# A change to a kernel

A Trainium2 kernel in raw Bass. Each change is traced through the code before it is run; then its result is given, and at the end why.

## The inputs

From the reference program:

~~~python
D_MODEL = 1024
BATCH = 1
SEQ = 512
DEPTH = 2
N_POOL_LAYERS = DEPTH // 2
N_ATTN_LAYERS = DEPTH - N_POOL_LAYERS
POOL_WINDOWS = (2, 4, 8, 16)
N_POOL_GROUPS = len(POOL_WINDOWS)
POOL_GROUP_DIM = D_MODEL // N_POOL_GROUPS
BRANCHES = ((128, 1), (512, 4), (2048, 16))
N_BRANCHES = len(BRANCHES)
HEAD_DIM = 64
N_HEADS = D_MODEL // HEAD_DIM
D_ATTN = N_HEADS * HEAD_DIM
ATTN_BLOCK = 128
D_FF = 2816
CONV_WIDTH = 3
EPS = 1e-6
ADA_SCALE = 0.5
CHUNK = 64
HEAD_DIM_2 = 128
MIX_WIDTH = D_MODEL
RET_WIDTH = MIX_WIDTH // 2
SB_WIDTH = MIX_WIDTH - RET_WIDTH
N_RET_HEADS = RET_WIDTH // HEAD_DIM_2
N_SB_HEADS = SB_WIDTH // HEAD_DIM_2
D_FF_2 = ((8 * D_MODEL // 3 + 255) // 256) * 256
SB_BLOCK = 128
ROPE_BASE = 10000.0
IN_WIDTHS = (RET_WIDTH, RET_WIDTH, RET_WIDTH, RET_WIDTH, SB_WIDTH, SB_WIDTH, SB_WIDTH)
IN_WIDTH = sum(IN_WIDTHS)
IN_SPLITS = tuple(int(c) for c in np.cumsum(IN_WIDTHS)[:-1])
_drawn_inputs = setup_inputs
def setup_inputs(seed=0):
    out = dict(first_inputs(seed))
    for name, value in second_inputs(seed + 1).items():
        if name != "x":
            out[name + "_2"] = value
    return out
def setup_inputs(seed=0):
    import zlib
    import numpy as np
    out = dict(_drawn_inputs(seed))
    spreads = {}
    factors = {'kv_norm_g': 4.282,
     'kv_ada_b': 5.988,
     'ffn_conv_b': 6.619,
     'ret_norm_g_2': 5.876,
     'sb_norm_g_2': 3.352,
     'norm2_g_2': 3.292,
     'final_g_2': 2.865}
    for name, (base, spread) in spreads.items():
        noise = np.random.default_rng([zlib.crc32(name.encode()), seed]).standard_normal(out[name].shape)
        drawn = base * np.exp(spread * noise) if base else spread * noise
        out[name] = __import__('jax').numpy.asarray(drawn.astype(out[name].dtype))
    for name, factor in factors.items():
        out[name] = (out[name] * factor).astype(out[name].dtype)
    return out
~~~

## The kernel

This version passes the check below. Parts that the changes do not touch are left out, as marked.

~~~python
import math
import numpy as np
import concourse.bass as bass
from concourse import mybir
F32 = mybir.dt.float32
F32R = mybir.dt.float32r
ALU = mybir.AluOpType
ACT = mybir.ActivationFunctionType
AX_X = mybir.AxisListType.X
D, S, F, KC, FC, HC = 1024, 512, 2816, 8, 22, 11
NEG = -1.0e30
EPS = 1e-6
SLOT = 2048
WSLOT = HC * 128
GRP = 5
PAIR_TILES = [("w_kv", 0, "k"), ("w_kv", 1, "k"), ("w_kv", 2, "k"), ("w_kv", 0, "v"), ("attn_w_q", 0, "q"),
              ("attn_w_q", 1, "q"), ("attn_w_q", 2, "q"), ("w_kv", 1, "v"), ("w_kv", 2, "v")]
HEADS = [(kind, x) for x in range(4) for kind in "sr"]
HEAD_TILES = {"r": (("k", 4), ("q", 0), ("v", 8), ("g", 12)), "s": (("k", 20), ("q", 16), ("v", 24))}
def plan():
    def ada(name, layer, first, blocks):
        return [("ada", first + i, [(name, layer, 0, KC, b, 1) for b in blocks[i:i + 2]])
                for i in range(0, len(blocks), 2)]
    def pairs(tiles):
        return [("main", None, tiles[i:i + 2]) for i in range(0, len(tiles), 2)]
    def mix(main, side, n=1):
        out, side = [], list(side)
        for m in main:
            out.append(m)
            out += side[:n]
            side = side[n:]
        return out, side
    def square(name, layer, blocks):
        return [(name, layer, 0, KC, n, 1) for n in blocks]
    def ffn(gate, up, down, layer):
        out = []
        for half in range(2):
            for j in range(half * HC, half * HC + HC):
                out.append(("main", None, [(gate[0], layer, 0, KC, gate[1] + j, 1),
                                           (up[0], layer, 0, KC, up[1] + j, 1)]))
            out += [("main", None, [(down, layer, half * HC, HC, n, 1)]) for n in range(8)]
        return out
    units = []
    shift, scale = ada("ada_w", 0, 0, list(range(8))), ada("ada_w", 0, 8, list(range(8, 16)))
    for i in range(4):
# ... lines 46 to 57 stand in the diff
        for name, g, what in PAIR_TILES:
            qkv.append((name, 0 if what == "q" else None, 0, KC, (24 if what == "v" else 0) + 8 * g + p, 1))
    units += pairs(qkv)
    units += pairs(square("attn_w_o", 0, range(8)))
    units += ffn(("ffn_w_up", 0), ("ffn_w_up", FC), "ffn_w_down", 1)
    for l in range(2):
        w = []
        for kind, x in HEADS:
            w += square("w_in_2", l, [b + x for _, b in HEAD_TILES[kind]])
        units += pairs(w)
        units += pairs(square("w_out_2", l, range(8)))
        units += ffn(("w_gate_2", 0), ("w_up_2", 0), "w_down_2", l)
    return units
def words(tile):
    return tile[3] * tile[5] * 128
COLS = [("ada_b", 96), ("kv_ada_b", 16), ("norm1_g", 16), ("norm2_g", 16), ("pool_scale", 8),
        ("kv_norm_g", 8), ("final_g", 8), ("norm1_g_2", 16), ("norm2_g_2", 16), ("final_g_2", 8),
        ("ret_norm_g_2", 8), ("sb_norm_g_2", 8), ("ffn_conv_w", 132), ("ffn_conv_b", 44)]
COL = {}
NCOL = 0
for _n, _k in COLS:
    COL[_n] = NCOL
    NCOL += _k
def slopes():
    def pow2(m):
        start = 2.0 ** (-(2.0 ** -(math.log2(m) - 3)))
        return [start ** (i + 1) for i in range(m)]
    s = np.asarray(pow2(32) + pow2(64)[0::2][:16], dtype=np.float32)
    return (-np.sort(-s)).reshape(3, 16)
def tables():
    p = np.arange(128)[:, None]
    q = np.arange(128)[None, :]
    base = np.zeros((128, 576), np.float32)
    base[:, 0:128] = p == q
    base[:, 128:256] = -(p > q).astype(np.float32)
    base[:, 256:384] = -1.0
    base[:, 384:512] = p < q
# ... lines 95 to 115 left out
UNITS = plan()
# ... lines 117 to 120 left out
TILES = [(u, j) for u, unit in enumerate(UNITS) if unit[0] != "ada" for j in range(len(unit[2]))]
# ... lines 122 to 124 left out
SLOTS = [n % 6 if n < 20 else n % 3 for n in range(sum(1 for u in UNITS if u[0] == "ada"))]
# ... lines 126 to 151 left out
def banks():
# ... lines 153 to 171 left out
    place(halves(14, 1, "norm1") + list(range(FFN0, FFN0 + 3)), (0, 1, 2, 3, 4, 5, 7, 6, 0, 1))
    for t in range(FFN0 + 3, ATT0 - 3):
        take(t)
    place(halves(ATT0 - 3, 2, "norm2") + list(range(ATT0, ATT0 + 3)), (5, 6, 0, 1, 5, 6, 7, 2, 3, 4))
# ... lines 176 to 181 left out
    place(halves(FFN1 - 3, 3, "norm3") + list(range(FFN1, FFN1 + 3)), (0, 1, 2, 3, 4, 5, 7, 6, 0, 1))
    for t in range(FFN1 + 3, IN0):
        take(t)
    for first, out, ffn, end in ((IN0, OUT0, FFN2, IN1), (IN1, OUT1, FFN3, NTILE)):
# ... lines 186 to 189 left out
        for t in range(out + 3, ffn):
            take(t, (2, 4, 5, 6, 7))
        for t in range(ffn, min(end, NTILE - 2)):
# ... lines 193 to 220 left out
    def wait_ge(self, sem, value):
        if value > self.met.get(id(sem), 0):
            self.engine.wait_ge(sem, value)
            self.met[id(sem)] = value
class Core:
    def __init__(self, nc, stream, cd, colsd, xt, basd, attd, retd, out):
# ... lines 227 to 239 left out
        self.BAS, self.ONE128 = at("BAS", 107584, 576), at("ONES", 109888, 128)
        self.PS = [nc.alloc_psum_tensor(f"PS{i}", [128, 512], F32) for i in range(8)]
# ... lines 242 to 292 left out
        self.ONES = self.ONE128[:, :]
# ... lines 294 to 299 left out
        self.mix = [sem(f"mix{i}") for i in range(5)]
# ... lines 301 to 304 left out
        self.kon, self.cond, self.ada, self.gain = sem("kon"), sem("cond"), sem("ada"), sem("gain")
        self.hi, self.lod, self.mm = sem("hi"), sem("lod"), sem("mm")
# ... lines 307 to 321 left out
        self.t0, self.t1, self.t2, self.fac, self.xs = (sem(n) for n in ("t0", "t1", "t2", "fac", "xs"))
# ... lines 323 to 338 left out
    def mod(self, first, n=8):
# ... lines 340 to 342 left out
    def whole(self, t):
# ... lines 344 to 346 left out
        if UNITS[u][0] == "mix":
            return self.MIX[n][:, o:o + words(UNITS[u][2][j])], self.mix[n], 16
# ... lines 349 to 375 left out
def pe_program(c):
    nc, q = c.nc, Queue(c.nc.tensor)
    PS = c.PS
# ... lines 379 to 382 left out
    def mm(out, weights, moving, start, stop):
        return nc.tensor.matmul(out, weights, moving, start=start, stop=stop, skip_group_check=True)
# ... lines 385 to 412 left out
    def group(t0, inputs, freed, order=tuple(range(8)), split=4, hook=None):
# ... lines 414 to 434 left out
    def norm(v, b):
# ... lines 436 to 438 left out
        mm(PS[b][:, :], c.ONES, c.SS[:, :], True, False)
        q.wait_ge(c.sq, SQN[v] + 8)
        mm(PS[b][:, :], c.ONES, c.squared(v, 7)[:, :], False, True).then_inc(c.nmm, 1)
        free[b] = (c.nln, NORMN[v] + 1)
    def half_norm(v, b, part):
        q.wait_ge(c.ssum, SUMN[v] + added(v, 6, part))
        vacate(b)
        mm(PS[b][:, 0:256], c.ONES, part_of(c.SS, 0, part), True, False)
        q.wait_ge(c.sq, SQN[v] + nth(v, 7, part))
        mm(PS[b][:, 0:256], c.ONES, part_of(c.squared(v, 7), 0, part), False, True).then_inc(c.nmm, 1)
        free[b] = (c.nln, NORMN[v] + 1 + part)
    def halves(t, H, L, v, bank, first, order=None):
# ... lines 451 to 456 left out
                q.wait_ge(*c.low(t + x))
                vacate(b)
                for k in order:
                    if (part, x, k) == (1, 0, order[4]):
                        half_norm(v, bank, 0)
                    ins = three(PS[b][:, 0:256], t + x, 128 * k, part_of(H, k, part), part_of(L, k, part), k == order[0],
                                k == order[-1])
                ins.then_inc(c.mm if part else c.half, 1)
                free[b] = (c.res, first + nth(v, 8 - m + x, part))
    def entry(t0, H, L, ready, v, bank, freed):
        def some(x, part, k):
            if k == part == 0:
                q.wait_ge(*c.low(t0 + x))
                vacate(BANK[t0 + x])
            q.wait_ge(*ready(part, k))
            return three(PS[BANK[t0 + x]][:, 256 * part:256 * part + 256], t0 + x, 128 * k, part_of(H, k, part),
                         part_of(L, k, part), k == part == 0, part == 1 and k == 7)
        for x in range(2):
            for k in range(4):
                some(x, 0, k)
        half_norm(v, bank, 1)
        for x, blocks in ((0, (4,)), (1, (4,)), (2, range(5))):
            for k in blocks:
                some(x, 0, k)
        for k in range(5, 8):
            for x in range(3):
                some(x, 0, k)
        for k in range(4):
            for x in range(3):
                some(x, 1, k)
        for x in range(3):
            for k in range(4, 8):
                ins = some(x, 1, k)
            ins.then_inc(c.mm, 1)
            free[BANK[t0 + x]] = freed[x]
    def normed(a):
# ... lines 493 to 505 stand in the diff
        w, sem, value = c.whole(t)
        q.wait_ge(sem, value)
        for j in range(2):
            k = 2 * t + j
            q.wait_ge(*mixed_in(k))
            for x in range(GRP):
                if k == 0:
                    vacate(x)
                o = 128 * (GRP * j + x)
                ins = mm(PS[x][:, :], w[:, o:o + 128], chunk(c.HF, k), k == 0, k == 7)
        ins.then_inc(c.mm, 1)
    for x in range(GRP):
        free[x] = (c.pu, x + 1)
    for n in range(3):
        plain(POOL_IN[n], c.HF, mixed_in, (c.pu, POOLED.index(n) + 1))
    for e, g in enumerate(GROUPS):
        for d in range(2):
            b = BANK["grp", d, g]
            w, sem, value = c.whole(POOL_GRP[d])
            q.wait_ge(sem, value)
            vacate(b)
            for i in range(2):
                n = 2 * g + i
                q.wait_ge(c.p3, POOLED.index(n) + 1)
                ins = mm(PS[b][:, :], w[:, 128 * n:128 * n + 128], chunk(c.PM, n), i == 0, i == 1)
            ins.then_inc(c.mm, 1)
            free[b] = (c.gol, 2 * e + d + 1)
    late_first = [2 * g + d for g in GROUPS for d in range(2)]
    for n in range(5):
        gemm(9 + n, c.H1H, c.H1L, lambda k: (c.gol, late_first.index(k) + 1), (c.res, RES["pool"] + n + 1),
             order=late_first)
    halves(14, c.H1H, c.H1L, 1, BANK["norm1"], RES["pool"], late_first)
    def ffn(f, t0, ready, scaled, mid=None):
        def freed(j, up):
            if up:
                return (c.gm, 22 * f + j + 1)
            return (c.yc, 22 * f + j + 1) if f < 2 else (c.sa, 22 * (f - 2) + j + 1)
        if scaled:
            v, bank = scaled
            entry(t0, c.H1H, c.H1L, normed(f + 1), v, bank, [freed(0, False), freed(0, True), freed(1, False)])
        for half in range(2):
            for jj in range(HC):
                j = half * HC + jj
                for up in range(2):
                    t = t0 + 30 * half + 2 * jj + up
                    if scaled and t < t0 + 3:
                        continue
                    gemm(t, c.H1H, c.H1L, ready, freed(j, up), mid if t == t0 else None)
            last = {0: (2, "norm2"), 3: (8, "last")}.get(f) if half else None
            for n in range(8 - HALVED[last[0]] if last else 8):
                gemm(t0 + 30 * half + 22 + n, c.GH[f], c.GL[f], lambda k: (c.gl, 22 * f + HC * half + k + 1),
                     (c.res, RES[t0] + 8 * half + n + 1))
            if last:
                halves(t0 + 60 - HALVED[last[0]], c.GH[f], c.GL[f], last[0], BANK[last[1]], RES[t0] + 8)
    ffn(0, FFN0, None, (1, BANK["norm1"]))
# ... lines 561 to 663 left out
    ffn(1, FFN1, None, (3, BANK["norm3"]))
# ... lines 665 to 686 left out
    def r3(l, x):
# ... lines 688 to 690 left out
        mm(PS[6][:, :], c.ONES, c.OB[1][:, :], True, True).then_inc(c.rm, 1)
# ... lines 692 to 722 left out
    def finish(l, x, r):
# ... lines 724 to 727 left out
        mm(PS[b][:, :], c.ONES, c.OC[r][:, :], True, True).then_inc(c.fmm, 1)
# ... lines 729 to 734 left out
    def both():
# ... lines 736 to 738 left out
        mm(PS[6][:, :], c.ONES, c.SG[:, :], True, True).then_inc(c.nmm2, 1)
        free[6] = (c.t0, 1)
    for l, first, out, f, ffn0 in ((0, IN0, OUT0, 2, FFN2), (1, IN1, OUT1, 3, FFN3)):
# ... lines 742 to 786 left out
        ffn(f, ffn0, split(16 * l + 8), None, lambda k: norm(5 + 2 * l, 7) if k == 2 else None)
    half_norm(8, BANK["last"], 1)
def act_program(c):
    nc, q = c.nc, Queue(c.nc.scalar)
    PS = c.PS
# ... lines 792 to 796 left out
    def prep(t):
        nonlocal made
        while made <= min(t, NTILE - 1):
            u, j = TILES[made]
            o, n = sum(words(x) for x in UNITS[u][2][:j]), words(UNITS[u][2][j])
            q.wait_ge(c.raw[PLACE[u] % 2], 16 * (PLACE[u] // 2 + 1))
            q.wait_ge(c.mm, mm_at(made - 3) if made >= SPLIT + 3 else mm_at(3))
            act(c.WH[made % 3][:, 0:n], c.RAW[PLACE[u] % 2][:, o:o + n]).then_inc(c.hi, 1)
            made += 1
    def square(v, k, second=False):
        if second:
            q.wait_ge(c.ssum2, {7: 0}.get(k, k - 1))
            q.wait_ge(c.ssum, SUMN[v] + 6 if k == 7 else 0)
            out = c.SG if k == 0 else c.NORM[v]["SQ"][0 if k == 7 else 1]
            act(out[:, :], c.xk(k), ACT.Square, scale=c.cols("final_g", k)).then_inc(c.sq2, 1)
            return
        q.wait_ge(c.nmm, NORMN[v])
        if v == 5:
            q.wait_ge(c.xs, 8)
        if v == 4:
            q.wait_ge(c.ssum, SUMN[v] + k - 1 if 2 <= k < 7 else 0)
            q.wait_ge(c.ssum2, 6 if k == 7 else 0)
        elif k >= 3:
            q.wait_ge(c.ssum, SUMN[v] + (6 if k == 7 else k - 2))
        act(c.squared(v, k)[:, :], c.xk(k), ACT.Square, scale=1.0).then_inc(c.sq, 1)
    def half_square(v, k, part, first):
        q.wait_ge(c.res, first + nth(v, k, part))
        q.wait_ge(c.nmm, NORMN[v])
        q.wait_ge(c.ssum, SUMN[v] + (added(v, k - 2, part) if k - 2 >= 8 - HALVED[v] else k - 2))
        act(part_of(c.squared(v, k), 0, part), part_of(c.XT, k, part), ACT.Square, scale=1.0).then_inc(c.sq, 1)
    def root(v, b, out):
        q.wait_ge(c.nmm, NORMN[v] + 1)
        q.wait_ge(c.kon, 1)
        act(out[:, :], PS[b][:, :], ACT.Ln, bias=c.EPSC, scale=1.0 / D).then_inc(c.nln, 1)
        q.wait_ge(c.nln, NORMN[v] + 1)
        act(out[:, :], out[:, :], ACT.Exp, scale=-0.5).then_inc(c.nrs, 1)
    def half_root(v, b, out, part):
        q.wait_ge(c.nmm, NORMN[v] + 1 + part)
        out = part_of(out, 0, part)
        act(out, PS[b][:, 0:256], ACT.Ln, bias=c.EPSC, scale=1.0 / D).then_inc(c.nln, 1)
        q.wait_ge(c.nln, NORMN[v] + 1 + part)
        act(out, out, ACT.Exp, scale=-0.5).then_inc(c.nrs, 1)
    def mixer_in(k):
        q.wait_ge(c.nt, k + 1)
        act(chunk(c.HF, k), c.NORM[0]["T"][k % 3][:, :], ACT.Identity, scale=c.AB[:, k:k + 1], bias=c.mod(k, 1)
            ).then_inc(c.nh, 1)
# ... lines 843 to 848 stand in the diff
        return make
    def edge(v, bank, first, t0, out, make):
        prep(t0 - 1)
        for k in (5, 6, 7):
            half_square(v, k, 0, first)
        half_root(v, bank, out, 0)
        make(0, 0)
        half_square(v, 5, 1, first)
        make(0, 1)
# ... lines 858 to 866 stand in the diff
        prep(t0 + 2)
        half_root(v, bank, out, 1)
        make(0, 7)
        for k in range(8):
            make(1, k)
    def split_x(k, gains, freed):
        q.wait_ge(c.mm, freed)
        act(chunk(c.H1H, k), c.xk(k), scale=gains[:, k:k + 1]).then_inc(c.xh, 1)
    table("silu")
    nc.scalar.dma_start(c.COND[:, :], c.cd.partition_broadcast(128)).then_inc(c.d_c, 16)
    q.wait_ge(c.d_c, 16)
    act(c.COND[:, :], c.COND[:, :], ACT.Silu).then_inc(c.cond, 1)
    table("natural_log_exp")
    for k in range(8):
        q.wait_ge(c.d_x[k // 2], 16)
        act(chunk(c.PM, k), c.xk(k), ACT.Square).then_inc(c.sq, 1)
    root(0, BANK["norm0"], c.NORM[0]["R"])
    for i in range(4):
        q.wait_ge(c.gain, i + 1)
        mixer_in(2 * i)
        mixer_in(2 * i + 1)
    for i, n in enumerate(POOLED):
        b = n - 3 if i < 5 else BANK[POOL_IN[n]]
        q.wait_ge(c.mm, 4 if i < 5 else mm_at(POOL_IN[n]))
        q.wait_ge(c.pz, 1)
        q.wait_ge(c.p3, i - 1)
        act(c.PU[i % 2][:, 16:528], PS[b][:, :]).then_inc(c.pu, 1)
        if i in (4, 6, 7):
            prep({4: 9, 6: 10, 7: 11}[i])
    for e, g in enumerate(GROUPS):
        for d in range(2):
            n = 2 * g + d
            q.wait_ge(c.mm, mm_at(POOL_IN[2]) + 2 * e + d + 1)
            act(chunk(c.H1H, n), PS[BANK["grp", d, g]][:, :], scale=c.cols("pool_scale", n)).then_inc(c.goh, 1)
    for n in range(5):
        prep(11 + n)
        q.wait_ge(c.res, RES["pool"] + n + 1)
        square(1, n)
    def ffn(f, t0, v=None, late=None, gains=None):
        if f < 2:
            prep(t0 + 2)
            for n in range(3):
                prep(t0 + 3 + n)
        for half in range(2):
            for jj in range(HC):
                j, i = half * HC + jj, jj % 2
                ta = t0 + 30 * half + 2 * jj
                n = 22 * f + j + 1
                SI = c.SI[f][i]
                prep(ta + 2)
                if late and ta == t0:
                    late()
                if f < 2:
                    q.wait_ge(c.mm, mm_at(ta))
                    q.wait_ge(c.gl, n - 2 if jj > 1 else 0)
                    act(c.Y[f][i][:, :], PS[BANK[ta]][:, :], ACT.Identity,
                        scale=c.cols("ffn_conv_w", f * 66 + 44 + j), bias=c.cols("ffn_conv_b", f * 22 + j)
                        ).then_inc(c.ya, 1)
                    q.wait_ge(c.yc, n)
                    act(SI[:, :], c.Y[f][i][:, :], ACT.Silu).then_inc(c.si, 1)
                else:
                    q.wait_ge(c.sa, n - 44)
                    act(SI[:, :], SI[:, :], ACT.Silu).then_inc(c.si, 1)
                prep(ta + 3)
                q.wait_ge(c.gm, n)
                if half and jj == 0:
                    q.wait_ge(c.mm, mm_at(t0 + 29))
                act(chunk(c.GH[f], jj), SI[:, :]).then_inc(c.gh, 1)
            if half:
                table("natural_log_exp")
            for n in range({0: 5, 3: 6}.get(f, 8) if half else 8):
                prep(t0 + 30 * half + 24 + n)
                if not half:
                    continue
                q.wait_ge(c.res, RES[t0] + 8 + n + 1)
                square(v, n)
                if f == 1:
                    square(v, n, True)
                if f == 3:
# ... lines 946 to 962 stand in the diff
        act(c.AV0[k % 6][:, :], chunk(c.AT, k), ACT.Identity, scale=c.AB[:, 16 + k:17 + k], bias=c.mod(48 + k, 1)
            ).then_inc(c.av0, 1)
        if k in (1, 4):
            prep(ATT0 + 3 + k // 3)
    def v_copy(p, x):
        q.wait_ge(c.vt, 3 * p + x + 1)
        q.wait_ge(c.pv, 4 * p - 4)
        act(chunk(c.VV[p % 2], x), PS[TURN["v", p, x]][:, :]).then_inc(c.vv, 1)
    def exps(p, m):
        u, w = 4 * p + m, 128 * sum(blocks(m))
        for hh in range(2):
            z = 8 * (u % 2) + 4 * hh
            sb = c.SB[u % 2][:, 512 * hh:512 * hh + w]
            q.wait_ge(c.mx, 2 * u + hh + 1)
            act(sb, sb, ACT.Exp, bias=c.STAT[:, z + 1:z + 2], scale=1.0, accum_out=c.STAT[:, z + 2:z + 3]
                ).then_inc(c.ex, 1)
    def p_copy(p, m):
        u = 4 * p + m
        q.wait_ge(c.tr, turned(u)[0] + 1)
        q.wait_ge(c.pv, u - 1)
        act(c.PT[u % 2][:, 0:512], PS[TURN["p", u, 0]][:, :]).then_inc(c.pta, 1)
    def o_copy(p, r):
        q.wait_ge(c.pv, 4 * p + r + 1)
        into = c.OT[:, 512 * p + 128 * r:512 * p + 128 * r + 128]
        act(into.rearrange("p (j r) -> p j r", r=4), PS[5][:, 0:128].rearrange("p (r j) -> p j r", r=4)).then_inc(c.ot, 1)
    def out_high(k):
        q.wait_ge(c.ot, 4 * k + 4)
        q.wait_ge(c.mm, mm_at(ATT0 + 68))
        act(chunk(c.H1H, k), chunk(c.OT, k)).then_inc(c.oh, 1)
    for t in range(72):
        p, x = divmod(t, 9)
        if p and x in (0, 2, 4, 7):
            p_copy(p - 1, {0: 0, 2: 1, 4: 2, 7: 3}[x])
        elif p and x in (1, 3, 5, 8):
            o_copy(p - 1, {1: 0, 3: 1, 5: 2, 8: 3}[x])
        prep(ATT0 + t + 2)
        if p and x in (0, 1):
# ... lines 1000 to 1040 left out
    for n in range(5):
        prep(WO0 + n + 2)
        q.wait_ge(c.res, RES[WO0] + n + 1)
        square(3, n)
    edge(3, BANK["norm3"], RES[WO0], FFN1, c.NORM[3]["R"], high(2, 3, 32, 72))
    table("silu")
    q.wait_ge(c.gain, 9)
    ffn(1, FFN1, 4, gains=c.AB[:, 0:8])
# ... lines 1049 to 1082 left out
    def gate(h):
# ... lines 1084 to 1109 left out
    for l, first, out, f, ffn0 in ((0, IN0, OUT0, 2, FFN2), (1, IN1, OUT1, 3, FFN3)):
# ... lines 1111 to 1113 left out
        for t in range(28):
# ... lines 1115 to 1122 left out
            elif ph == 1 and x:
                gate(h - 1)
# ... lines 1125 to 1152 left out
        gate(h)
# ... lines 1154 to 1159 left out
        for n in range(8):
            prep(out + n + 2)
            q.wait_ge(c.res, RES[out] + n + 1)
            square(5 + 2 * l, n)
# ... lines 1164 to 1169 left out
        ffn(f, ffn0, 6 + 2 * l, late, None if l else c.cols("norm1_g_2", 8, 8))
# ... lines 1171 to 1182 left out
def dve_program(c):
    nc, q = c.nc, Queue(c.nc.vector)
    PS = c.PS
    made, adas, steps = SPLIT, 0, 0
    ada = [u for u in range(len(UNITS)) if UNITS[u][0] == "ada"]
# ... lines 1188 to 1196 left out
    def modulation():
        nonlocal adas
        first = UNITS[ada[adas]][1]
        AR, sem, value = c.slot(ada[adas])
        q.wait_ge(sem, value)
        q.wait_ge(c.cond, 1)
        q.wait_ge(c.d_co, 16)
        for n in range(2):
            src = AR[:, 1024 * n:1024 * n + 1024]
            bias = c.cols("ada_b", first + n) if first < 96 else c.cols("kv_ada_b", first - 96 + n)
            ins = nc.vector.tensor_tensor_reduce(src, src, c.COND[:, :], 1.0, bias, ALU.mult, ALU.add,
                                                 c.mod(first + n, 1))
        ins.then_inc(c.ada, 1)
        adas += 1
    def prep(t):
        nonlocal made
        while made <= min(t, NTILE - 1):
            u, j = TILES[made]
            while made >= FFN0 and adas < len(ada) and ada[adas] < u:
                modulation()
            o, n, i = sum(words(x) for x in UNITS[u][2][:j]), words(UNITS[u][2][j]), made % 3
            q.wait_ge(c.hi, made + 1 - SPLIT)
            q.wait_ge(c.mm, mm_at(made - 3) if made >= SPLIT + 3 else mm_at(3))
            tt(c.WL[i][:, 0:n], c.RAW[PLACE[u] % 2][:, o:o + n], c.WH[i][:, 0:n].bitcast(F32), ALU.subtract
               ).then_inc(c.lod, 1)
            made += 1
    def gains(n, first, name, i, scale, count=8):
        q.wait_ge(c.ada, adas)
        q.wait_ge(c.d_co, 16)
        stt(c.AB[:, first:first + count], c.mod(scale, count), 1.0, c.cols(name, i, count), ALU.add, ALU.mult
            ).then_inc(c.gain, 1)
        q.wait_ge(c.gain, n)
    def add_square(v, k):
        if k in (0, 7):
            return
        q.wait_ge(c.sq, SQN[v] + k + 1)
        q.wait_ge(c.ssum, SUMN[v] + k - 1)
        tt(c.SS[:, :], c.SS[:, :], c.squared(v, k)[:, :], ALU.add).then_inc(c.ssum, 1)
    def over_rms(k):
        q.wait_ge(c.nrs, 1)
        q.wait_ge(c.nh, k - 2 if k >= 3 else 0)
        tt(c.NORM[0]["T"][k % 3][:, :], c.xk(k), c.NORM[0]["R"][:, :], ALU.mult).then_inc(c.nt, 1)
    def edge(v, first, gate, t0, divide, shift, low):
        def left(k, part):
            half_residual(first, k, t0 - 8 + k, part, gate, v)
        prep(t0 - 1)
        for k in (5, 6):
            left(k, 0)
            half_sum(v, k, 0)
        left(7, 0)
        for n in range(18):
            if n < 16:
                divide(n)
            if 1 <= n < 17:
                shift(n - 1)
            if n >= 2:
                low(n - 2)
            if n == 0:
                left(5, 1)
            elif n == 2:
                half_sum(v, 5, 1)
# ... lines 1258 to 1266 stand in the diff
                prep(t0 + 2)
    def half_sum(v, k, part):
        q.wait_ge(c.sq, SQN[v] + nth(v, k, part))
        q.wait_ge(c.ssum, SUMN[v] + added(v, 7 - HALVED[v], 0))
        S = part_of(c.SS, 0, part)
        tt(S, S, part_of(c.squared(v, k), 0, part), ALU.add).then_inc(c.ssum, 1)
    def half_residual(first, k, t, part, gate, v):
        if part:
            q.wait_ge(c.mm, mm_at(t))
        else:
            q.wait_ge(c.half, HALFN[v] + k - 7 + HALVED[v])
        x, P = part_of(c.XT, k, part), PS[BANK[t, part]][:, 0:256]
        if gate is None:
            tt(x, P, x, ALU.add).then_inc(c.res, 1)
        else:
            stt(x, P, c.mod(gate + k, 1), x, ALU.mult, ALU.add).then_inc(c.res, 1)
    def over_root(a, v, first):
        def make(e):
            part, k = divmod(e, 8)
            n = 16 * a - 16
            q.wait_ge(c.nrs, NORMN[v] + 1 + part)
            q.wait_ge(c.res, first + nth(v, 7, part))
            q.wait_ge(c.nh, 8 + n + e - 2 if e > 2 else 8 + n)
            q.wait_ge(c.nv, n + e - 2 if e > 2 else n)
            tt(c.NORM[v]["T"][e % 3][:, 0:256], part_of(c.XT, k, part), part_of(c.NORM[v]["R"], 0, part), ALU.mult
               ).then_inc(c.nt, 1)
        return make
    def shifted(a, v, gains, shift):
        def make(e):
            k, n = e % 8, 16 * a - 16
            q.wait_ge(c.nt, 8 + n + e + 1)
            q.wait_ge(c.nld, n + e - 3 if e > 3 else n)
            nc.vector.tensor_scalar(c.NORM[v]["V"][e % 4][:, 0:256], c.NORM[v]["T"][e % 3][:, 0:256],
                                    c.AB[:, gains + k:gains + k + 1], c.mod(shift + k, 1), ALU.mult, ALU.add
                                    ).then_inc(c.nv, 1)
        return make
    def low_half(a, v):
        def make(e):
            part, k = divmod(e, 8)
            n = 16 * a - 16
            q.wait_ge(c.nv, n + e + 1)
            q.wait_ge(c.nh, 8 + n + e + 1)
            tt(part_of(c.H1L, k, part), c.NORM[v]["V"][e % 4][:, 0:256], part_of(c.H1H, k, part).bitcast(F32),
               ALU.subtract).then_inc(c.nld, 1)
        return make
    def residual(first, n, t, gate=None):
        b = BANK[t]
        q.wait_ge(c.mm, mm_at(t))
        if gate is None:
            tt(c.xk(n), PS[b][:, :], c.xk(n), ALU.add).then_inc(c.res, 1)
        else:
            stt(c.xk(n), PS[b][:, :], c.mod(gate + n, 1), c.xk(n), ALU.mult, ALU.add).then_inc(c.res, 1)
        q.wait_ge(c.res, first + n + 1)
    def split_x(first, k, gains):
        q.wait_ge(c.xh, first + k + 1)
        stt(chunk(c.H1L, k), c.xk(k), gains[:, k:k + 1], chunk(c.H1H, k).bitcast(F32), ALU.mult, ALU.subtract
            ).then_inc(c.xl, 1)
    for i in range(4):
        modulation()
        modulation()
# ... lines 1327 to 1333 stand in the diff
        nc.vector.memset(buf[:, 0:16], 0.0)
    nc.vector.memset(pads[-1][:, 0:16], 0.0).then_inc(c.pz, 1)
    def pooled(i):
        g = POOLED[i] // 2
        u, V = c.PU[i % 2], c.PV[i % 2]
        q.wait_ge(c.pz, 1)
        q.wait_ge(c.pu, i + 1)
        src, sh = u, 1
        for n in range(g + 1):
            d = V[n % 2]
            step(tt(d[:, 16:528], src[:, 16:528], src[:, 16 - sh:528 - sh], ALU.add))
            src, sh = d, 2 * sh
        p = chunk(c.PM, POOLED[i])
        step(stt(p, src[:, 16:528], 1.0 / sh, u[:, 16:528], ALU.mult, ALU.subtract))
        q.wait_ge(c.d_bas, 16)
        step(tt(p[:, 0:sh], src[:, 16:16 + sh], c.MEANS[:, 16 * g:16 * g + sh], ALU.mult))
        tt(p[:, 0:sh], p[:, 0:sh], u[:, 16:16 + sh], ALU.subtract).then_inc(c.p3, 1)
    for i in range(8):
        pooled(i)
        if i in (4, 6, 7):
            prep({4: 9, 6: 10, 7: 11}[i])
    for e, g in enumerate(GROUPS):
        for d in range(2):
            n = 2 * g + d
# ... lines 1358 to 1370 stand in the diff
            for n in range(3):
                prep(t0 + 3 + n)
        for half in range(2):
            for jj in range(HC):
                j, i = half * HC + jj, jj % 2
                ta = t0 + 30 * half + 2 * jj
                n = 22 * f + j + 1
                SI = c.SI[f][i]
                prep(ta + 2)
                if f < 2:
                    Y, P = c.Y[f][i], PS[BANK[ta]]
                    w = [c.cols("ffn_conv_w", f * 66 + 22 * x + j) for x in range(3)]
                    q.wait_ge(c.ya, n)
                    step(stt(Y[:, 1:512], P[:, 0:511], w[1], Y[:, 1:512], ALU.mult, ALU.add))
                    stt(Y[:, 2:512], P[:, 0:510], w[0], Y[:, 2:512], ALU.mult, ALU.add).then_inc(c.yc, 1)
                else:
                    q.wait_ge(c.mm, mm_at(ta))
                    q.wait_ge(c.nrs, NORMN[6 if f == 2 else 8])
                    tt(SI[:, :], PS[BANK[ta]][:, :], c.SG[:, :], ALU.mult).then_inc(c.sa, 1)
                prep(ta + 3)
                q.wait_ge(c.mm, mm_at(ta + 1))
                if f < 2:
                    q.wait_ge(c.si, n)
                else:
                    q.wait_ge(c.sp, n - 44)
                tt(SI[:, :], SI[:, :], PS[BANK[ta + 1]][:, :], ALU.mult).then_inc(c.gm, 1)
                q.wait_ge(c.gh, n)
                tt(chunk(c.GL[f], jj), SI[:, :], chunk(c.GH[f], jj).bitcast(F32), ALU.subtract).then_inc(c.gl, 1)
            for n in range({0: 5, 3: 6}.get(f, 8) if half else 8):
                t = t0 + 30 * half + 22 + n
                prep(t + 2)
                residual(RES[t0] + 8 * half, n, t, gate)
                if not half:
                    continue
                add_square(v, n)
                if f == 1 and n:
                    q.wait_ge(c.sq2, n + 1)
                    q.wait_ge(c.ssum2, n - 1)
                    tt(c.SG[:, :], c.SG[:, :], c.NORM[v]["SQ"][0 if n == 7 else 1][:, :], ALU.add).then_inc(c.ssum2, 1)
                if gains is not None:
                    split_x(16 * f - 16, n, gains)
    gains(5, 8, "norm2_g", 0, 32)
    edge(1, RES["pool"], 16, FFN0, over_root(1, 1, RES["pool"]), shifted(1, 1, 8, 24), low_half(1, 1))
    ffn(0, FFN0, 2, 40)
# ... lines 1415 to 1513 left out
    tt(c.AB[:, 0:8], c.cols("final_g", 0, 8), c.cols("norm1_g_2", 0, 8), ALU.mult).then_inc(c.gain, 1)
    q.wait_ge(c.gain, 9)
    ffn(1, FFN1, 4, 88, c.AB[:, 0:8])
# ... lines 1517 to 1573 left out
    for l, first, out, f, ffn0 in ((0, IN0, OUT0, 2, FFN2), (1, IN1, OUT1, 3, FFN3)):
# ... lines 1575 to 1632 left out
        ffn(f, ffn0, 6 + 2 * l, None, None if l else c.cols("norm1_g_2", 8, 8))
# ... lines 1634 to 1649 left out
def pool_program(c):
# ... lines 1651 to 1654 left out
    nc.gpsimd.memset(c.ONES, 1.0)
    nc.gpsimd.memset(c.EPSC, EPS).then_inc(c.kon, 1)
    for k in (0, 2, 4, 6):
        q.wait_ge(c.oh, k + 1)
        tt(chunk(c.H1L, k), chunk(c.OT, k), chunk(c.H1H, k).bitcast(F32), ALU.subtract).then_inc(c.olp, 1)
    for l in range(2):
        for x in range(4):
            h = 4 * l + x
            for n, (what, bufs) in enumerate((("k", c.K), ("q", c.Q))):
                dst, tp = bufs[(2 * x + 1) % 3][:, :], c.TMP[what][:, :]
                q.wait_ge(c.tmp2, 2 * h + n + 1)
                q.wait_ge(c.turn, l + 1)
                tt(tp, tp, c.SIN, ALU.mult).then_inc(c.sinp, 1)
                q.wait_ge(c.rot, 2 * h + n + 1)
                q.wait_ge(c.sinp, 2 * h + n + 1)
                tt(dst, dst, tp, ALU.add).then_inc(c.rq, 1)
        for n in range(22):
            SI = c.SI[2][n % HC % 2][:, :]
            q.wait_ge(c.si, 44 + 22 * l + n + 1)
            tt(SI, SI, c.SG[:, :], ALU.mult).then_inc(c.sp, 1)
def sp_program(c):
    nc, q = c.nc, Queue(c.nc.sync)
    def load(u):
        n = PLACE[u]
        if UNITS[u][0] == "mix":
            dst, sem = c.MIX[n], c.mix[n]
        elif UNITS[u][0] == "main":
            dst, sem = c.RAW[n % 2], c.raw[n % 2]
            if n >= 2:
                for t, (v, _) in enumerate(TILES):
                    if UNITS[v][0] == "main" and PLACE[v] == n - 2:
                        q.wait_ge(*(c.low(t) if t >= SPLIT else (c.mm, mm_at(t))))
        else:
            dst, sem, _ = c.slot(u)
            earlier = [m for m in range(n) if SLOTS[m] == SLOTS[n]]
            if earlier:
                q.wait_ge(c.ada, earlier[-1] + 1)
# ... lines 1692 to 1701 stand in the diff
    for u in range(6, len(UNITS)):
        load(u)
        if after.get(u) == ATT0 + 5:
            q.wait_ge(c.al0, 8)
            nc.sync.dma_start(c.ATT[:, :], c.attd).then_inc(c.d_att, 16)
        elif u in after:
            q.wait_ge(c.mm, mm_at((IN0 if after[u] == IN0 + 5 else IN1) - 1))
            nc.sync.dma_start(c.RT[:, :], c.retd).then_inc(c.d_ret, 16)
    for part in range(2):
        for k in range(8):
            q.wait_ge(c.yd, 8 * part + k + 1)
            nc.sync.dma_start(c.out[128 * k:128 * k + 128, 256 * part:256 * part + 256], part_of(c.XT, k, part)
                              ).then_inc(c.d_out, 16)
    q.wait_ge(c.d_out, 256)
def program(nc, *arrays):
    c = Core(nc, *arrays)
    with nc.Block():
        sp_program(c)
        pe_program(c)
        act_program(c)
        dve_program(c)
        pool_program(c)
def lay_out(inputs):
    parts = []
    for unit, _, tiles in UNITS:
        block = []
        for name, layer, k0, kn, n, nn in tiles:
            m = inputs[name] if layer is None else inputs[name][layer]
            if name == "pool_w_grp":
                m = m.reshape(1024, 256)
            b = m[128 * k0:128 * (k0 + kn), 128 * n:128 * (n + nn)]
            if unit == "ada":
                block.append(b.T)
            else:
                block.append(b.reshape(kn, 128, nn * 128).transpose(1, 0, 2).reshape(128, -1))
        parts.append(np.concatenate(block, axis=1).reshape(-1))
    stream = np.concatenate(parts)
    cols = np.concatenate([np.ascontiguousarray(inputs[n]).reshape(-1, 128).T for n, _ in COLS], axis=1)
    assert cols.shape == (128, NCOL)
# ... lines 1741 to 1754 left out
~~~

## The check

Each version is built for the chip and then run in the instruction-level simulator with its race detector on. The run must end, and the outputs must be finite and agree with the reference within bounds. A version can fail by a data race, a semaphore race, a deadlock, NaN or inf, wrong values, a read of memory that it has not written, or a refusal by the build. The simulator fills memory that was never written with NaN and refuses most reads of bytes that still belong to an earlier tile. The race detector takes semaphore waits and drains, with what follows from them, as order. Queue order serves between TensorE's matmuls and transposes, except in the row-tile case below; on another engine it does not order a compute instruction's write after an earlier compute instruction's read, whatever the distance. It also counts as data races, when nothing orders them, two engines on one PSUM bank and 32-partition quadrant, reads included; two matmuls from different row tiles of one tiling mode into one bank and quadrant; and two Pool instructions in which different Q7 cores both read or both write the same 16 partitions, the cores being counted from each operand's start partition. A wait on an engine's compute instruction covers its earlier compute instructions. Most reads of SBUF or PSUM bytes last written under another tensor's name are refused, padding included.

## Change 1, to the kernel above

~~~diff
--- before.py
+++ after.py
@@ -46,12 +46,17 @@
         units += [scale[i], shift[i], ("mix", None, [("pool_w_in", 0, 2 * i, 2, 8 - GRP, GRP)])]
     gate = ada("ada_w", 0, 16, list(range(16, 24)))
     pool = pairs(square("pool_w_in", 0, range(8 - GRP)) + square("pool_w_out", 0, range(8)))
-    units += pool[:1] + gate[:2] + [("mix", None, square("pool_w_grp", 0, range(2)))] + gate[2:]
-    units += pool[1:2] + ada("ada_w", 0, 24, list(range(24, 40))) + pool[2:]
+    second = ada("ada_w", 0, 24, list(range(24, 40)))
+    units += pool[:1] + gate + second[:1] + [("mix", None, square("pool_w_grp", 0, range(2)))]
+    units += pool[1:2] + second[1:7] + pool[2:3] + second[7:] + pool[3:]
     side = ada("ada_w", 0, 40, list(range(40, 48)))
     side += ada("ada_w", 1, 48, list(range(48))) + ada("kv_ada_w", None, 96, list(range(16)))
-    out, side = mix(ffn(("ffn_w_up", 0), ("ffn_w_up", FC), "ffn_w_down", 0), side)
-    assert not side
+    first = ffn(("ffn_w_up", 0), ("ffn_w_up", FC), "ffn_w_down", 0)
+    units += first[:2]
+    out, side = mix(first[2:5], side, 2)
+    units += out
+    out, side = mix(first[5:], side)
+    assert not side and out[-1][0] == out[-2][0] == out[-3][0] == "main"
     units += out
     qkv = []
     for p in range(8):
@@ -493,13 +498,18 @@
         return lambda part, k: (c.nld, 16 * a - 16 + 8 * part + k + 1)
     def split(first):
         return lambda k: (c.xl, first + k + 1)
+    def idle(n):
+        for i in range(n):
+            mm(PS[0][:, 0:128], c.ONES, c.ONES, True, True)
     b = BANK["norm0"]
     q.wait_ge(c.kon, 1)
+    idle(16)
     for k in range(8):
         q.wait_ge(c.sq, k + 1)
         ins = mm(PS[b][:, :], c.ONES, chunk(c.PM, k), k == 0, k == 7)
     ins.then_inc(c.nmm, 1)
     free[b] = (c.nln, 1)
+    idle(16)
     def mixed_in(k):
         return c.nh, k + 1
     for t in range(4):
@@ -843,6 +853,7 @@
     def high(a, v, gains, shift):
         def make(part, k):
             e = 8 * part + k
+            q.wait_ge(c.gain, 5)
             q.wait_ge(c.nt, 8 + 16 * a - 16 + e + 1)
             act(part_of(c.H1H, k, part), c.NORM[v]["T"][e % 3][:, 0:256], ACT.Identity,
                 scale=c.AB[:, gains + k:gains + k + 1], bias=c.mod(shift + k, 1)).then_inc(c.nh, 1)
@@ -858,9 +869,9 @@
         prep(t0)
         make(0, 2)
         make(0, 3)
+        prep(t0 + 1)
         half_square(v, 6, 1, first)
         make(0, 4)
-        prep(t0 + 1)
         make(0, 5)
         half_square(v, 7, 1, first)
         make(0, 6)
@@ -946,17 +957,16 @@
                     act(c.xk(n), c.xk(n), scale=c.cols("final_g_2", n)).then_inc(c.gained, 1)
                 if gains is not None:
                     split_x(n, gains, mm_at(t0 + 51))
-    q.wait_ge(c.gain, 5)
     edge(1, BANK["norm1"], RES["pool"], FFN0, c.NORM[1]["R"], high(1, 1, 8, 24))
     table("silu")
     ffn(0, FFN0, 2)
     def for_kv(part, k):
+        q.wait_ge(c.gain, 7)
         q.wait_ge(c.at, 8 * part + k + 1)
         act(part_of(c.AH, k, part), part_of(c.AT, k, part), ACT.Identity, scale=c.AB[:, 24 + k:25 + k],
             bias=c.mod(96 + k, 1)).then_inc(c.ah1, 1)
         if part:
             act(chunk(c.H1H, k), chunk(c.AT, k), ACT.Identity, scale=c.AB[:, 16 + k:17 + k], bias=c.mod(48 + k, 1))
-    q.wait_ge(c.gain, 7)
     edge(2, BANK["norm2"], RES[FFN0] + 8, ATT0, c.SG, for_kv)
     for k in range(8):
         q.wait_ge(c.al0, k - 5)
@@ -1258,9 +1268,9 @@
                 prep(t0)
             elif n == 4:
                 left(6, 1)
+                prep(t0 + 1)
             elif n == 5:
                 half_sum(v, 6, 1)
-                prep(t0 + 1)
             elif n == 6:
                 left(7, 1)
             elif n == 7:
@@ -1327,7 +1337,7 @@
         gains(i + 1, 2 * i, "norm1_g", 2 * i, 8 + 2 * i, 2)
         over_rms(2 * i)
         over_rms(2 * i + 1)
-    for i in range(6):
+    for i in range(5):
         modulation()
     pads = [*c.PU, *c.PV[0], *c.PV[1]]
     for buf in pads[:-1]:
@@ -1358,13 +1368,14 @@
             q.wait_ge(c.goh, 2 * e + d + 1)
             stt(chunk(c.H1L, n), PS[BANK["grp", d, g]][:, :], c.cols("pool_scale", n), chunk(c.H1H, n).bitcast(F32),
                 ALU.mult, ALU.subtract).then_inc(c.gol, 1)
+        if e in (0, 1):
+            modulation()
     for n in range(5):
         prep(11 + n)
         q.wait_ge(c.ada, 12)
         residual(RES["pool"], n, 9 + n, 16)
         modulation()
         add_square(1, n)
-    modulation()
     def ffn(f, t0, v=None, gate=None, gains=None):
         if f < 2:
             prep(t0 + 2)
@@ -1692,10 +1703,11 @@
         src = c.stream[UOFF[u]:UOFF[u + 1]].rearrange("(p n) -> p n", p=128)
         nc.sync.dma_start(dst[:, 0:USIZE[u]], src).then_inc(sem, 16)
     nc.sync.dma_start(c.CO[:, :], c.colsd).then_inc(c.d_co, 16)
+    load(0)
     for n in range(4):
         nc.sync.dma_start(c.XT[:, 1024 * n:1024 * n + 1024].rearrange("p (k t) -> p k t", k=2),
                           c.xt[256 * n:256 * n + 256, :].rearrange("(k p) t -> p k t", p=128)).then_inc(c.d_x[n], 16)
-    for u in range(6):
+    for u in range(1, 6):
         load(u)
     nc.sync.dma_start(c.BAS[:, :], c.basd).then_inc(c.d_bas, 16)
     after = {TILES[t][0]: t for t in (ATT0 + 5, IN0 + 5, IN1 + 5)}
~~~

### Trace

1. Hunks in order.
- `plan`: ada units are re-dealt around `pool` and `first`. `PLACE`, `SLOTS`, stream offsets and SP load order follow.
- PE: `idle(16)` twice, 128 columns into `PS[0]`, around the norm0 matmuls.
- ACT `high`: `q.wait_ge(c.gain, 5)` moves inside `make`. ACT `edge`: `prep(t0 + 1)` moves ahead of `half_square(v, 6, 1, first)`.
- ACT: the two waits in front of `edge(1)` and `edge(2)` go; `for_kv` gets `c.gain` 7.
- DVE `edge`: `prep(t0 + 1)` moves from n=5 to n=4.
- DVE: 5 modulations instead of 6, one more after each of group passes e=0 and e=1, and the trailing one removed.
- SP: `load(0)` comes before the x loads, then `range(1, 6)`.

2. Unit counts. `shift` and `scale` are 8 ada units, `gate` 4, `second` 8, `side` 4+24+8 = 36: 56 in all. `ffn` gives 2*(11+8) = 38 main units. `first[:2]` carries no ada, `first[2:5]` takes 6, and `first[5:]` (33 units) takes the remaining 30, leaving three bare mains at the end. `not side` and `out[-1][0] == out[-2][0] == out[-3][0] == "main"` both hold. The order among non-ada units is unchanged, so tile numbers stay: 0-3 mixes, 4-5 `pool[0]`, 6-7 group, 8-9 `pool[1]`, 10-11, 12-13, 14-15, 16, and FFN0 = 17.

3. Does each modulation happen before its reader? The DVE does 8 in the gain loop, then 5 (n=8..12), one each at e=0 and e=1 (n=13, 14), and 5 in the residual loop (n=15..19): 20, as before (8+6+5+1). `residual(..., 16)` needs blocks 16-23, n=8..11; `q.wait_ge(c.ada, 12)` covers them. `gains(5, 8, "norm2_g", 0, 32)` waits `c.ada` at `adas` = 20, which covers blocks 24-39.

4. Can SP and DVE block each other before FFN0? Ada loads with n<20 wait for ada n-5. n=12 waits 7, inside the first eight; n=13 waits 8; n=18 waits 13, reached by the five-pass loop, whose n=8..12 are already loaded. `pool[2]` (main 2) waits `mm_at(5)`. Then n=19 waits ada 14, raised in pass e=0. To get there the DVE needs `prep(11)`, hence tiles 10 and 11 from `pool[2]`, which stands ahead of n=19 in the stream. Had `pool[2]` come after n=19 this would be a cycle; `units += pool[1:2] + second[1:7] + pool[2:3] + second[7:]` avoids it. `pool[3]` waits `low(9)`, made after `pooled(4)`; `pool[4]` waits `low(11)`; `pool[5]` waits `low(13)`, made at n=2. The last pass reads n=19, loaded before `pool[3]`.

5. FFN0 part. Slots are n=20→2, 21→0, 22→1, 23→2, 24→0, 25→1. The stream runs `first[2]`, 20, 21, `first[3]`, 22, 23, `first[4]`, 24, 25, `first[5]`, 26. n=20 waits ada 15, n=21 waits 19, n=22 waits 20: all reached. n=23 waits ada 21. The DVE performs n=20 and 21 when it preps tile FFN0+6 of `first[3]`, because `ada[adas] < u`, and both are loaded. n=24 and 25 wait 22 and 23, raised at tile FFN0+8 of `first[4]`, which needs only n=22 and 23 loaded. A middle trip with single ada units, n=26, waits 24, reached at that same tile. At the end every ada unit precedes tile FFN0+57, prepped at residual n=3 of the second half, before `edge(2)`. The gate blocks 40-47 are n=20..23, done by FFN0+8; the first residual waits `mm_at` of tile FFN0+22, whose matmul follows later `lod` increments. That also orders the scalar read.

6. AR slots against their next load: `q.wait_ge(c.ada, earlier[-1] + 1)` still names the previous user. Slots 3-5 last hold n=15..17, now consumed at residual passes 0 to 2, earlier than before. `c.slot` addresses are left out, but for n<20 no slot read moves later except n=13. Its slot 1 is used again by n=19, so its memory is still slot memory then.

7. Idle matmuls. `ONES` is filled by Pool; `q.wait_ge(c.kon, 1)` stands before the first `idle(16)`, and the increment is on the later memset, which covers the earlier one. Output is 128x128 in one bank, with start and stop set. `c.ONES` is already a matmul weight; as moving operand it is a 128-column SBUF read. The first burst precedes every other PSUM use.

8. Does the second burst collide? ACT `root` reads `PS[BANK["norm0"]]` after `nmm`, while the burst writes `PS[0]`. If norm0 were bank 0 this would be a PE/ACT conflict, which the Trainium skill's PSUM page treats as an error per bank and quadrant. The assignment is left out. No printed line places norm0 in bank 0, so this stays an open risk rather than a finding. After the burst the pool-in groups write `PS[0]` on the same engine with k == 0 as start, clearing bits and overwriting. No semaphore is raised, so `mm` and `nmm` counts hold.

9. Moved gain waits. In `edge(1)` ACT now runs `half_square` and `half_root` before waiting. `half_square` waits `c.res` from `half_residual`, issued by the DVE after `gains(5, ...)`, so no DVE access formerly ordered by gain 5 is lost. `high.make` waits before reading `AB` and `mod`. For `edge(2)`, `for_kv` waits 7 before `AB[:, 24 + k]`. Previously ACT waited 7 ahead of any square, and DVE `edge` needs those squares, so gain 7 must be raised before DVE `edge(2)` needs them. Its first `c.res` wait and then `for_kv` keep the order. `edge(3)` asks for 5, already met.

10. Moved prep. ACT: `make(0, 3)`, `prep(t0 + 1)`, `half_square(6, 1)`. DVE at n=4: `divide(4)`, `shift(3)`, `low(2)`, `left(6, 1)`, then prep, which waits `hi`. ACT reaches that prep needing `nt` only for e=3, issued at n=3, plus raw and `mm_at(t0 - 2)`. `left(6, 1)` waits that same `mm_at(t0 - 2)`, and PE `halves` gets there needing only part-0 sums, issued earlier. `low(2)` needs `nh` of e=2, before the ACT prep. ACT `make(0, 4)` follows the prep and uses `divide(4)`, already issued. No cycle. The overwritten WH/WL slot is that of t0-2, guarded by the same `mm_at`. Sum order is unchanged: `half_sum(6)` still comes at n=5 after `sq`.

11. PE `entry` needs `low(t0+1)` before `half_norm(v, bank, 1)`; the DVE now makes it earlier, which relaxes things. SP `load(0)` early is the same transfer with the same semaphore. The group mix loads later and keeps its own semaphore, waited through `c.whole(POOL_GRP[d])`.

12. Weighing. Counts, load cycle and gain ordering close. The riskiest new access is the second `idle(16)` into `PS[0]` beside ACT's read of norm0; only the omitted bank assignment settles it, while other `PS[0]` users are ordered by PE queue order and `vacate(x)`. The riskiest ordering, n=19 against tiles 10-11, is closed by `pool[2:3]` standing before `second[7:]`. The forecast is a pass, with a bank conflict as the leading alternative.

Verdict before the run: it passes the check (chance of passing: 85 in 100).

### Result

The version passed the check. It also gave the right result on a Trainium2 chip.

## Why change 1 passed

A near version deadlocked:

~~~text
DeadlockException: Deadlock detected!
simulate(): machine quiescent with 57 timeline(s) still parked — deadlock:
  core 0 I-1104: parked on SemWait { wait: SyncWait { sync_type: semaphore, id: 150, ant_name: Some("pu"), wait_mode: sem_ge_imm, wait_value: Some(8), wait_reg: None }, receive_overhead_ns: 29 }
  core 0 I-15040: parked on SemWait { wait: SyncWait { sync_type: semaphore, id: 105, ant_name: Some("raw0"), wait_mode: sem_ge_imm, wait_value: Some(32), wait_reg: None }, receive_overhead_ns: 8 }
[cut]
~~~

From that version to this one:

~~~diff
--- before.py
+++ after.py
@@ -49,5 +49,5 @@
     second = ada("ada_w", 0, 24, list(range(24, 40)))
     units += pool[:1] + gate + second[:1] + [("mix", None, square("pool_w_grp", 0, range(2)))]
-    units += pool[1:2] + second[1:] + pool[2:]
+    units += pool[1:2] + second[1:7] + pool[2:3] + second[7:] + pool[3:]
     side = ada("ada_w", 0, 40, list(range(40, 48)))
     side += ada("ada_w", 1, 48, list(range(48))) + ada("kv_ada_w", None, 96, list(range(16)))
~~~

The risky place is the order in which SP issues loads. `load` makes ada unit 19 wait `q.wait_ge(c.ada, earlier[-1] + 1)`. Slot 1 last held unit 13, so the value is 14. The DVE performs 8 + 5 modulations before `pooled`, and the fourteenth comes only in the `GROUPS` loop under `if e in (0, 1)`, behind all eight `pooled` passes and `prep(11)`.

In the near version `second[1:]` put unit 19 ahead of `pool[2]`, which carries tiles 10 and 11. SP waits for ada 14, so `pool[2]` is never issued. ACT reaches `prep(10)` after i = 6 and waits `16 * (PLACE[u] // 2 + 1)`; with `PLACE` 2 that is `raw0` at 32, as the message prints. The eighth `pu` increment sits behind that prep. The message's `pu` wait of 8 is likely PE's, in `vacate` for a bank that `plain` left free at `(c.pu, POOLED.index(n) + 1)`. The DVE stops earlier than `pooled(7)`: after `pooled(6)` its own `prep(10)` waits `c.hi` for tile 10, which ACT raises only past the `raw0` wait. The DVE therefore never reaches modulation 14, and the cycle closes.

`second[1:7] + pool[2:3] + second[7:]` breaks it: units 13 to 18 wait for at most ada 13, already reachable, and `pool[2]` goes out before unit 19. The deciding rule comes from the code: a wait on the in-order SP program holds every later load. The passing version also gave the right result on the chip.

The trace in hindsight. The forecast was right. Step 4 decided it: n=19 waits ada 14, that increment needs `prep(11)`, and tiles 10 and 11 must stand ahead of n=19; it named the near version's cycle without seeing its run. Steps 2 and 3 recount correctly: 56 ada units, three bare main units at the end, and 20 modulations before `gains(5, ...)`. Step 5 has one slip: it says that ada 22 and 23 are both raised at tile FFN0+8, but ada 22 is raised by n=21 at tile FFN0+6, and only 23 and 24 come at FFN0+8. The slip is harmless, since n=24 can only load sooner.

Step 8 left the bank of norm0 open because `banks` is partly left out; the clean race-detector run settles that the second `idle(16)` meets no unordered ACT read. Step 9 argued about gain 7 partly over left-out DVE lines, and the pass settles that too.

To carry over. When loads are reordered or their consumers delayed, compute for each buffer reuse the semaphore value it waits for. Then check that everything the engine needs before raising that value is already ahead of the load in the issuing queue.
